# A change to a kernel

A Trainium2 kernel in Tile. Each change is traced through the code before it is run; then its result is given, and at the end why.

## The inputs

From the reference program:

~~~python
D_MODEL = 1024
BATCH = 1
SEQ = 128
DEPTH = 1
DEC_BATCH = 1
DEC_SEQ = 512
PAST_LEN = 128
GRID_W = 64
Q_BLOCK = 128
ROPE_BASE = 10000.0
NORM_EPS = 1e-6
MASK_VALUE = -1e30
LOG_FLOOR = 1e-30
N_MOD = 6
N_BRANCH = 4
BRANCH_W = 512
D_FF = 4 * D_MODEL
HGRN_HEADS = 4
HGRN_DK = 128
HGRN_DV = 128
HGRN_CHUNK = 32
SWA_HEADS = 8
SWA_KV_HEADS = 2
SWA_HEAD_DIM = 64
SWA_WINDOW = 128
MLA_HEADS = 8
MLA_Q_RANK = 256
MLA_KV_RANK = 128
MLA_NOPE = 64
MLA_ROPE = 32
MLA_V = 64
GQA_HEADS = 8
GQA_KV_HEADS = 2
GQA_HEAD_DIM = 64
D_IN = sum(w for _, w in IN_SPLITS)
kernel_name = 'hybrid_diffusion_prefix_trunk_step'
~~~

The reference program's inputs, by name, type and shape:

~~~text
x_prompt: float32 [1, 128, 1024]
x_sample: float32 [1, 512, 1024]
state_hgrn: float32 [1, 1, 2, 4, 128, 128]
cache_swa_k: float32 [1, 1, 128, 2, 64]
cache_swa_v: float32 [1, 1, 128, 2, 64]
cache_mla_ckv: float32 [1, 1, 128, 128]
cache_mla_kr: float32 [1, 1, 128, 32]
cache_gqa_k: float32 [1, 1, 128, 2, 64]
cache_gqa_v: float32 [1, 1, 128, 2, 64]
c: float32 [1, 1024]
c_ctx: float32 [1024]
w_ada: float32 [1, 1024, 6144]
b_ada: float32 [1, 6144]
norm_mix_pre: float32 [1, 1024]
norm_mix_post: float32 [1, 1024]
norm_mlp_pre: float32 [1, 1024]
norm_mlp_post: float32 [1, 1024]
w_in: float32 [1, 1024, 8608]
hgrn_lb_fwd: float32 [1, 512]
hgrn_lb_bwd: float32 [1, 512]
hgrn_norm: float32 [1, 512]
swa_sink: float32 [1, 8]
mla_q_norm: float32 [1, 256]
mla_kv_norm: float32 [1, 128]
mla_w_uq: float32 [1, 256, 768]
mla_w_ukv: float32 [1, 128, 1024]
gqa_q_norm: float32 [1, 64]
gqa_k_norm: float32 [1, 64]
w_branch: float32 [1, 4, 512, 1024]
w_out: float32 [1, 1024, 1024]
w_mlp_in: float32 [1, 1024, 4096]
w_mlp_out: float32 [1, 4096, 1024]
~~~

## The kernel

This version passes the check below. Parts that the changes do not touch are left out, as marked.

~~~python
from contextlib import ExitStack
import numpy as np
import concourse.bass as bass
import concourse.tile as tile
from concourse import mybir
from concourse._compat import with_exitstack
from concourse.masks import make_identity
F32 = mybir.dt.float32
F32R = mybir.dt.float32r
U8 = mybir.dt.uint8
AF = mybir.ActivationFunctionType
ALU = mybir.AluOpType
AX = mybir.AxisListType
PSUM = bass.MemoryType.PSUM
D = 1024
TS = 512
TP = 128
T = TS + TP
NT = T // 128
HALF = T // 2
# ... lines 21 to 24 left out
OFF = {}
_o = 0
for _n, _w in (('hq', 512), ('hff', 512), ('hfb', 512), ('hi', 512), ('hg', 512), ('sq', 512), ('sk', 128),
               ('sv', 128), ('mcq', 256), ('mckv', 128), ('mkr', 32), ('gq', 512), ('gk', 128), ('gv', 128),
               ('gates', 4096)):
# ... lines 30 to 35 stand in the diff
        inv = np.float32(10000.0) ** (-np.arange(nf, dtype=np.float32) / np.float32(nf))
        t = np.arange(TS)
        ang = np.stack([(t // 64).astype(np.float32)[:, None] * inv, (t % 64).astype(np.float32)[:, None] * inv], 1)
        cos = np.cos(ang)[:, :, None, :].repeat(2, 2)
        sin = np.sin(ang)
        sin = np.stack([sin, -sin], 2)
        both = np.stack([cos.reshape(TS, d), sin.reshape(TS, d)], 1).astype(np.float32)
        return both.reshape(4, 128, 2, d).transpose(1, 0, 2, 3)
# ... lines 44 to 54 left out
def trunk(ctx, tc, I, O):
    nc = tc.nc
    V, S, G, PE = nc.vector, nc.scalar, nc.gpsimd, nc.tensor
# ... lines 58 to 69 stand in the diff
        return pss.tile([128, 2, 512], F32, tag="sc", name="sc")
# ... lines 71 to 80 stand in the diff
        return t.rearrange(f"p ({' '.join(names)}) -> p {' '.join(names)}", **dict(zip(names, dims)))
    def small(n=512, name="tk"):
        return tk.tile([128, 512], F32, tag="tk", name=name)[:, 0:n]
    def f(ap):
        return ap.bitcast(F32)
# ... lines 86 to 92 left out
    def rest(out, src, hi):
        V.tensor_tensor(out=out, in0=src, in1=f(hi), op=ALU.subtract)
    ident = cp.tile([128, 128], F32, name="ident")
# ... lines 96 to 118 stand in the diff
    V.tensor_tensor(out=lbr, in0=vcol[:, 32:40], in1=vcol[:, 32:40], op=ALU.subtract)
    S.activation(out=lb, in_=lbr, func=AF.Exp)
    V.reciprocal(out=lbr, in_=lb)
    V.tensor_tensor(out=lb, in0=lb, in1=lbr, op=ALU.mult)
    V.tensor_tensor(out=lb, in0=lb, in1=lb, op=ALU.subtract)
    V.tensor_scalar(out=oml, in0=lb, scalar1=-1.0, scalar2=1.0, op0=ALU.mult, op1=ALU.add)
    csig = cp.tile([128, 16], F32, name="csig")
    S.activation(out=csig, in_=vcol[:, 0:16], func=AF.Sigmoid)
    cpad = cp.tile([128, 8, 32], F32, name="cpad")
    V.memset(cpad, 0.0)
    for g in range(2):
        V.tensor_tensor(out=cpad[:, :, g:g + 1], in0=csig[:, g * 8:g * 8 + 8].unsqueeze(2),
                        in1=vcol[:, g * 8:g * 8 + 8].unsqueeze(2), op=ALU.mult)
    ones12 = cp.tile([1, 32], F32, name="ones12")
# ... lines 133 to 135 left out
    V.memset(pow_half, -0.5)
    def rsqrt_mean(ssq, n, w, out):
# ... lines 138 to 182 stand in the diff
                PE.transpose(out=tp[:, k, :], in_=xn[:, 128 * kk:128 * kk + 128], identity=ident)
            tmp = small(name="ht").rearrange("p (k t) -> p k t", k=4)
# ... lines 185 to 191 left out
    def wtile(rows, k0, c0, n, nk):
        raw = wp.tile([128, 1024], F32, tag="wr", name="wr", bufs=3)
        hi = wp.tile([128, 1024], F32R, tag="wh", name="wh")
# ... lines 195 to 201 stand in the diff
        return v(hi), v(lo)
    def plain(w):
        def rows(k0, nk, c0, n):
            yield slice(0, 128), w[k0 * 128:(k0 + nk) * 128, c0:c0 + n].rearrange("(k p) n -> p k n", p=128)
        return rows
    def wgroup(rows, c0, n, k0=0, nk=8):
        per = min(nk, 1024 // (512 if n > 256 else 256))
        out = []
        for k in range(0, nk, per):
            hi, lo = wtile(rows, k0 + k, c0, n, per)
            out += [(hi[:, j], lo[:, j]) for j in range(per)]
        return out
    def t_block(w, m0, X, evac, halves=((0, HALF), (HALF, HALF)), m=128):
        nk = len(w)
        for t0, tn in halves:
            ps = mm_tile()
            for k in range(nk):
                wh, wl = w[k][0][:, m0:m0 + m], w[k][1][:, m0:m0 + m]
                a, b = X[k][0][:, t0:t0 + tn], X[k][1][:, t0:t0 + tn]
                PE.matmul(out=ps[0:m, 0:tn], lhsT=wh, rhs=a, start=(k == 0), stop=False)
# ... lines 222 to 236 stand in the diff
    for tt in range(NT):
        x = big(F32, D, name="x")
        dma(out=x, in_=x_rows(tt))
        xn = xn_all[tt // 2][:, tt % 2]
        ssq = sm.tile([128, 1], F32, tag="ssq", name="ssq")
        S.activation(out=xn, in_=x, func=AF.Square, accum_out=ssq)
# ... lines 243 to 253 stand in the diff
    V.tensor_copy(out=lev_sb, in_=lev_f)
    dma(out=win_sb, in_=I['k_win'])
    sink_b = cp.tile([128, 8], F32, name="sink_b")
    dma(out=sink_b, in_=I['swa_sink'][0].partition_broadcast(128))
    nsink = cp.tile([128, 8], F32, name="nsink")
    V.tensor_scalar(out=nsink, in0=sink_b, scalar1=-1.0, scalar2=None, op0=ALU.mult)
    OT = {}
# ... lines 261 to 270 stand in the diff
        w = wgroup(w_in, OFF['hq'] + 256 * hp, 256)
        for m in range(2):
            def ev(ps, t0, tn, m=m):
                S.activation(out=q[:, m, t0:t0 + tn], in_=ps, func=AF.Sigmoid)
                V.tensor_tensor(out=q[:, m, t0:t0 + tn], in0=q[:, m, t0:t0 + tn], in1=ps, op=ALU.mult)
            t_block(w, 128 * m, hT, ev)
        fg = big(F32, 2, 2, T, name="hf")
        kk = big(F32, 2, 2, T, name="hk")
        for d, nm in enumerate(('hff', 'hfb')):
            w = wgroup(w_in, OFF[nm] + 256 * hp, 256)
            for m in range(2):
                col = 4 * d + 2 * hp + m
                def ev(ps, t0, tn, m=m, d=d):
                    S.activation(out=fg[:, d, m, t0:t0 + tn], in_=ps, func=AF.Sigmoid)
                    S.activation(out=kk[:, d, m, t0:t0 + tn], in_=ps, func=AF.Sigmoid, scale=-1.0)
# ... lines 286 to 288 left out
                G.tensor_scalar(out=kk[:, d, m], in0=kk[:, d, m], scalar1=oml[:, col:col + 1], scalar2=1.0,
                                op0=ALU.mult, op1=ALU.mult)
# ... lines 291 to 349 stand in the diff
                dma(out=st[:, 2 * d + m, 0], in_=I['state_hgrn'][0, 0, d, hd])
        for d in range(2):
            for m in range(2):
# ... lines 353 to 359 left out
                for j, c in enumerate(need[d]):
                    PE.matmul(out=u[:, 128 * j:128 * j + 128], lhsT=kt[:, j], rhs=hV[:, c, 128 * hd:128 * hd + 128],
                              start=True, stop=True)
# ... lines 363 to 369 stand in the diff
                dma(out=O['state'][0, 0, d, hd], in_=fin)
        for c in range(5):
# ... lines 372 to 386 left out
            tp = tp_tile()
            for m in range(2):
                hd = 2 * hp + m
# ... lines 390 to 423 stand in the diff
        t2 = small(n * d, name="rt")
        xv = x.rearrange("p (n d) -> p n d", d=d)
        G.tensor_tensor(out=t2.rearrange("p (n d) -> p n d", d=d), in0=xv, in1=sin, op=ALU.mult)
        V.tensor_tensor(out=out.rearrange("p (n d) -> p n d", d=d), in0=xv, in1=cos, op=ALU.mult)
# ... lines 428 to 432 left out
    def q_evac(src, Q, hs, t0, tn, scale):
        for a in range(2):
            r, o = slice(64 * a, 64 * a + 64), slice(64 - 64 * a, 128 - 64 * a)
            hi, lo = Q[a][r, hs, t0:t0 + tn], Q[a][o, hs, t0:t0 + tn]
            S.activation(out=hi, in_=src[r], func=AF.Copy, scale=scale)
            V.scalar_tensor_tensor(out=lo, in0=src[r], scalar=scale, in1=f(hi), op0=ALU.mult, op1=ALU.subtract)
    def k_evac(src, K, k0, kn):
        for a in range(2):
# ... lines 441 to 444 left out
            rest(K[r, 2, k0:k0 + kn], src[r], hi)
    def unit(n, c, heads, qt, nk, score, pv_mm, sink=False, bands=None):
# ... lines 447 to 453 stand in the diff
            if W > 512:
                sv = sc[:, :, 0:W // 2]
                pv = Pt[:, i, 0:W].rearrange("p (a n) -> p a n", a=2)
# ... lines 457 to 478 left out
        if sink:
# ... lines 480 to 482 left out
            V.tensor_tensor(out=den, in0=den, in1=es, op=ALU.add)
        V.reciprocal(out=rden, in_=den)
# ... lines 485 to 491 stand in the diff
            for kk in range(kn):
                for i in range(2):
# ... lines 494 to 496 left out
            else:
                V.tensor_copy(out=PT[:, kt:kt + kn], in_=tp[:, 0:kn])
        o = pv_tile()
# ... lines 500 to 511 stand in the diff
        def keys_T(src, k0):
            tp = tp_tile()
# ... lines 514 to 517 left out
        for tt in range(NT):
            ps = tok_block(wk, 256, hT, tt)
            key0 = 128 * (tt + 1)
            S.activation(out=Vt[:, tt + 1], in_=ps[:, 128:256], func=AF.Copy)
# ... lines 522 to 538 stand in the diff
        x = small(w, name="tx")
# ... lines 540 to 560 left out
        PE.matmul(out=out, lhsT=Qa, rhs=Ka, start=True, stop=False)
        PE.matmul(out=out, lhsT=Qa[r], rhs=Klo[r], start=False, stop=True)
    yT = [big(F32, 4, T, name="yT") for _ in range(2)]
    def branch_rows(n, paired):
        w = I['w_branch'][0, n]
        def rows(k0, nk, c0, nn):
            if not paired:
                yield slice(0, 128), w[k0 * 128:(k0 + nk) * 128, c0:c0 + nn].rearrange("(k p) n -> p k n", p=128)
            else:
                for kv in range(2):
# ... lines 571 to 598 stand in the diff
                        V.tensor_tensor(out=y[:, t], in0=ps, in1=g[:, t], op=ALU.mult)
                    else:
                        V.tensor_tensor(out=g[:, t], in0=ps, in1=g[:, t], op=ALU.mult)
                        V.tensor_tensor(out=y[:, t], in0=y[:, t], in1=g[:, t], op=ALU.add)
                    if out is not None:
                        hi, lo = out[kk]
# ... lines 605 to 611 stand in the diff
            for j in range(4):
# ... lines 613 to 626 left out
    Q, K, Vt = gqa_like(1, 'sq', 'sk', I['cache_swa_k'][0, 0], I['cache_swa_v'][0, 0], O['swa_k'], O['swa_v'], None)
# ... lines 628 to 634 stand in the diff
    dma(out=kg_b, in_=I['gqa_k_norm'][0].partition_broadcast(128))
    Q, K, Vt = gqa_like(3, 'gq', 'gk', I['cache_gqa_k'][0, 0], I['cache_gqa_v'][0, 0], O['gqa_k'], O['gqa_v'],
# ... lines 637 to 643 stand in the diff
        qg = small(256, name="mqg")
        kg = small(128, name="mkg")
        dma(out=qg, in_=I['mla_q_norm'][0].partition_broadcast(128))
        dma(out=kg, in_=I['mla_kv_norm'][0].partition_broadcast(128))
# ... lines 648 to 666 left out
        dma(out=cc[:, 0:128], in_=I['cache_mla_ckv'][0, 0])
# ... lines 668 to 676 stand in the diff
            S.activation(out=x[:, 256:384], in_=ps[:, 256:384], func=AF.Square, accum_out=ssq[:, 1:2])
# ... lines 678 to 694 left out
            for j in range(2):
                PE.transpose(out=tp[:, j], in_=x[:, 128 * j:128 * j + 128], identity=ident)
# ... lines 697 to 705 stand in the diff
            for k in range(nk):
                raw = wp.tile([128, 1024], F32, tag="wr", name="wr", bufs=3)
                wd = 8 * (a + b)
                dma(out=raw[:, 0:wd], in_=src[k * 128:(k + 1) * 128])
                hi = wp.tile([128, 1024], F32R, tag="wh", name="wh")
# ... lines 711 to 717 left out
                parts[0].append((hi[:, 0:8 * a], lo[:, 0:8 * a]))
# ... lines 719 to 733 stand in the diff
            Qa = [Qv[:, a] for a in range(2)]
            for j in range(2):
                def ev(ps, t0, tn, j=j):
                    q_evac(ps, Qa, j, t0, tn, MS)
                t_block([(x[0], x[1]) for x in wu['uq'][0]], 128 * (2 * h4 + j), cX, ev)
# ... lines 739 to 745 stand in the diff
                    hi, lo, h2 = (QR[32 * r:32 * r + 32, e, t] for r in range(3))
# ... lines 747 to 753 stand in the diff
                S.activation(out=Vt[:, kt], in_=ps[:, 0:256], func=AF.Copy)
            for j in range(2):
                K = big(F32R, 3, T + 128, name="mK")
                def ev(ps, t0, tn):
                    k_evac(ps, K, t0, tn)
                t_block(wu['ukv'][0], 128 * (2 * h4 + j), kX, ev, halves=((0, 384), (384, 384)))
                for qt in range(5):
# ... lines 761 to 768 left out
                    def pv_mm(out, a, kt, PTa, start, stop):
                        h = 2 * j + a
# ... lines 771 to 821 stand in the diff
                r = sm.tile([128, 1], F32, tag="rstd", name="rstd")
# ... lines 823 to 844 stand in the diff
                ps = tok_block(w, 512, hid, tt)
                ys = y2(tt)[:, 512 * j:512 * j + 512]
                if qd == 0:
# ... lines 848 to 856 stand in the diff
_FULL = {'swa_k': (1, 1, 128, 2, 64), 'swa_v': (1, 1, 128, 2, 64), 'mla_ckv': (1, 1, 128, 128),
# ... lines 858 to 862 left out
    arrays, I = {}, {}
# ... lines 864 to 867 left out
        I[name] = nc.dram_tensor(f"in_{name}", a.shape, mybir.dt.from_np(a.dtype), kind="ExternalInput").ap()
    O = {name: nc.dram_tensor(f"out_{name}", shape, F32, kind="ExternalOutput").ap() for name, shape in _OUTS}
# ... lines 870 to 873 left out
~~~

## The check

Each version is built for the chip and then run in the instruction-level simulator with its race detector on. The run must end, and the outputs must be finite and agree with the reference within bounds. A version can fail by a data race, a semaphore race, a deadlock, NaN or inf, wrong values, a read of memory that it has not written, or a refusal by the build. The simulator fills memory that was never written with NaN and refuses most reads of bytes that still belong to an earlier tile. Tile gives a tile its slot at its first write; tiles of one tag take their slots in the order in which the code first writes them, while other ready work may be reordered; a deadlock over slots is found when the kernel is built.

## Change 1, to the kernel above

~~~diff
--- before.py
+++ after.py
@@ -30,6 +30,8 @@
     OFF[_n] = _o
     _o += _w
 LEVELS = (1, 2, 4, 8, 16, 32, 64)
+SLOTS = 13
+WBUFS = 3
 def shape_constants():
     def rope(d):
         nf = d // 4
@@ -58,12 +60,14 @@
     dma = nc.sync.dma_start
     cp = ctx.enter_context(tc.tile_pool(name="cp", bufs=1))
     sm = ctx.enter_context(tc.tile_pool(name="sm", bufs=6))
-    wp = ctx.enter_context(tc.tile_pool(name="wp", bufs=4))
-    bg = ctx.enter_context(tc.tile_pool(name="bg", bufs=11))
+    wp = ctx.enter_context(tc.tile_pool(name="wp", bufs=WBUFS))
+    bg = ctx.enter_context(tc.tile_pool(name="bg", bufs=SLOTS))
     tk = ctx.enter_context(tc.tile_pool(name="tk", bufs=4))
+    mixers = ExitStack()
+    mc = mixers.enter_context(tc.tile_pool(name="mc", bufs=1))
     psm = ctx.enter_context(tc.tile_pool(name="psm", bufs=2, space=PSUM))
     pss = ctx.enter_context(tc.tile_pool(name="pss", bufs=2, space=PSUM))
-    pst = ctx.enter_context(tc.tile_pool(name="pst", bufs=1, space=PSUM))
+    pst = ctx.enter_context(tc.tile_pool(name="pst", bufs=2, space=PSUM))
     def mm_tile():
         return psm.tile([128, 512], F32, tag="mm", name="mm")
     def sc_tile():
@@ -71,10 +75,10 @@
     def tp_tile():
         return pst.tile([128, 4, 128], F32, tag="tp", name="tp")
     def pv_tile():
-        return pst.tile([128, 512], F32, tag="pv", name="pv")
-    def big(dt, *dims, name="g", pool=None):
+        return pst.tile([128, 512], F32, tag="tp", name="pv")
+    def big(dt, *dims, name="g"):
         n = int(np.prod(dims))
-        t = (pool or bg).tile([128, 2560], dt, tag="g", name=name)[:, 0:n]
+        t = bg.tile([128, 2560], dt, tag="g", name=name)[:, 0:n]
         if len(dims) == 1:
             return t
         names = "abcd"[:len(dims)]
@@ -96,23 +100,24 @@
     make_identity(nc, ident)
     def x_rows(tt):
         return I['x_sample'][0, tt * 128:(tt + 1) * 128, :] if tt < 4 else I['x_prompt'][0]
-    vrows = cp.tile([40, 128], F32, name="vrows")
+    vrows = cp.tile([44, 128], F32, name="vrows")
     for r0, n, ap in ((0, 8, I['c'].rearrange("o (k p) -> (o k) p", p=128)),
                       (8, 8, I['c_ctx'].rearrange("(k p) -> k p", p=128)),
                       (16, 8, I['norm_mix_pre'][0].rearrange("(k p) -> k p", p=128)),
                       (24, 8, I['norm_mlp_pre'][0].rearrange("(k p) -> k p", p=128)),
                       (32, 4, I['hgrn_lb_fwd'][0].rearrange("(k p) -> k p", p=128)),
-                      (36, 4, I['hgrn_lb_bwd'][0].rearrange("(k p) -> k p", p=128))):
+                      (36, 4, I['hgrn_lb_bwd'][0].rearrange("(k p) -> k p", p=128)),
+                      (40, 4, I['hgrn_norm'][0].rearrange("(k p) -> k p", p=128))):
         dma(out=vrows[r0:r0 + n], in_=ap)
-    rope_sb = cp.tile([128, 4 * 2 * 64 + 4 * 2 * 32], F32, name="rope_sb")
-    lev_sb = cp.tile([128, 7, 128], U8, name="lev_sb")
-    win_sb = cp.tile([128, 2, 128], F32, name="win_sb")
+    rope_sb = mc.tile([128, 4 * 2 * 64 + 4 * 2 * 32], F32, name="rope_sb")
+    lev_sb = mc.tile([128, 7, 128], U8, name="lev_sb")
+    win_sb = mc.tile([128, 2, 128], F32, name="win_sb")
     rope64 = rope_sb[:, 0:512].rearrange("p (t c d) -> p t c d", t=4, c=2)
     rope32 = rope_sb[:, 512:768].rearrange("p (t c d) -> p t c d", t=4, c=2)
     vt_ps = tp_tile()
-    PE.transpose(out=vt_ps[:, 0, 0:40], in_=vrows, identity=ident[0:40, 0:40])
-    vcol = cp.tile([128, 40], F32, name="vcol")
-    V.tensor_copy(out=vcol, in_=vt_ps[:, 0, 0:40])
+    PE.transpose(out=vt_ps[:, 0, 0:44], in_=vrows, identity=ident[0:44, 0:44])
+    vcol = cp.tile([128, 44], F32, name="vcol")
+    V.tensor_copy(out=vcol, in_=vt_ps[:, 0, 0:44])
     lb = cp.tile([128, 8], F32, name="lb")
     lbr = cp.tile([128, 8], F32, name="lbr")
     oml = cp.tile([128, 8], F32, name="oml")
@@ -138,45 +143,60 @@
         ms = sm.tile([128, 16], F32, tag="ms", name="ms")
         V.tensor_scalar(out=ms[:, 0:n], in0=ssq, scalar1=1.0 / w, scalar2=EPS, op0=ALU.mult, op1=ALU.add)
         G.tensor_tensor(out=out, in0=ms[:, 0:n], in1=pow_half[:, 0:n], op=ALU.pow)
-    modcol = cp.tile([128, 3, 4, 4, 2], F32, name="modcol")
-    modrow = {}
-    def ada(gr):
-        ps = pv_tile()
-        b = big(F32, 2048, name="bada")
-        dma(out=b[0:1], in_=I['b_ada'][0:1, gr * 2048:(gr + 1) * 2048])
+    modcol = cp.tile([128, 12, 4, 2], F32, name="modcol")
+    def ada_src(k, nk, p, n):
+        return I['w_ada'][0, k * 128:(k + nk) * 128, p * 512:(p + n) * 512].rearrange("(k p) c -> p k c", p=128)
+    def ada_early(pieces):
+        def load(k):
+            if k % 2 == 0:
+                load.w = big(F32, 2, 2, 512, name="wada")
+                for j, p in enumerate(pieces):
+                    dma(out=load.w[:, :, j], in_=ada_src(k, 2, p, 1))
+            return [load.w[:, k % 2, j] for j in range(2)]
+        return ada(pieces, load)
+    def ada_late(p0):
+        def load(k):
+            out = []
+            for j in range(0, 4, 2):
+                w = wp.tile([128, 1024], F32, tag="wr", name="wada2", bufs=3)
+                dma(out=w, in_=ada_src(k, 1, p0 + j, 2)[:, 0])
+                out += [w[:, 0:512], w[:, 512:1024]]
+            return out
+        return ada(range(p0, p0 + 4), load)
+    def ada(pieces, load):
+        n = len(pieces)
+        ps = pst.tile([128, 512], F32, tag="tp", name="adaps")
         for k in range(8):
-            w = big(F32, 2048, name="wada")
-            dma(out=w, in_=I['w_ada'][0, k * 128:(k + 1) * 128, gr * 2048:(gr + 1) * 2048])
-            for j in range(4):
-                PE.matmul(out=ps[32 * j:32 * j + 32, :], lhsT=cpad[:, k, :], rhs=w[:, 512 * j:512 * j + 512],
-                          start=(k == 0), stop=False, tile_position=(0, 32 * j))
-        for j in range(4):
-            PE.matmul(out=ps[32 * j:32 * j + 32, :], lhsT=ones12, rhs=b[0:1, 512 * j:512 * j + 512],
-                      start=False, stop=True, tile_position=(0, 32 * j))
-        row = cp.tile([128, 512], F32, name=f"modrow{gr}", tag="modrow", bufs=2)
-        S.activation(out=row, in_=ps, func=AF.Copy)
-        modrow[gr] = row
+            for j, w in enumerate(load(k)):
+                PE.matmul(out=ps[32 * j:32 * j + 32, :], lhsT=cpad[:, k, :], rhs=w, start=(k == 0), stop=False,
+                          tile_position=(0, 32 * j))
+        for j, p in enumerate(pieces):
+            b = small(name="bada")
+            dma(out=b[0:1], in_=I['b_ada'][0:1, p * 512:(p + 1) * 512])
+            PE.matmul(out=ps[32 * j:32 * j + 32, :], lhsT=ones12, rhs=b[0:1], start=False, stop=True,
+                      tile_position=(0, 32 * j))
+        row = small(name="modrow")
+        S.activation(out=row[0:32 * n], in_=ps[0:32 * n], func=AF.Copy)
         tp = tp_tile()
         for i in range(4):
-            PE.transpose(out=tp[:, i, :], in_=row[:, 128 * i:128 * i + 128], identity=ident)
-        for g in range(2):
-            V.tensor_copy(out=modcol[:, gr, :, :, g].rearrange("p j i -> p i j"),
-                          in_=tp.rearrange("p i (j r) -> p i j r", j=4)[:, :, :, g])
+            PE.transpose(out=tp[:, i, 0:32 * n], in_=row[0:32 * n, 128 * i:128 * i + 128],
+                         identity=ident[0:32 * n, 0:32 * n])
+        for j, p in enumerate(pieces):
+            V.tensor_copy(out=modcol[:, p], in_=tp[:, :, 32 * j:32 * j + 2])
+        return row
     def mcol(which):
-        gr, j = divmod(2 * which, 4)
-        return modcol[:, gr, j:j + 2].rearrange("p j i g -> p (j i) g")
-    def make_scale(which, gain_rows, name):
-        s = cp.tile([128, 8, 2], F32, name=name)
-        gain = vcol[:, gain_rows:gain_rows + 8].unsqueeze(2).to_broadcast([128, 8, 2])
-        V.scalar_tensor_tensor(out=s, in0=mcol(which), scalar=1.0, in1=gain, op0=ALU.add, op1=ALU.mult)
-        return s
+        return modcol[:, 2 * which:2 * which + 2].rearrange("p j i g -> p (j i) g")
+    def make_scale(s, which, gain_rows, half):
+        gain = vcol[:, gain_rows + 4 * half:gain_rows + 4 * half + 4].unsqueeze(2).to_broadcast([128, 4, 2])
+        V.scalar_tensor_tensor(out=s[:, 4 * half:4 * half + 4], in0=mcol(which)[:, 4 * half:4 * half + 4], scalar=1.0,
+                               in1=gain, op0=ALU.add, op1=ALU.mult)
     def new_T(n, name):
         his = [big(F32R, 4, T, name=name + "h") for _ in range(n // 4)]
         los = [big(F32R, 4, T, name=name + "l") for _ in range(n // 4)]
         return his, los, [(his[k // 4][:, k % 4], los[k // 4][:, k % 4]) for k in range(n)]
-    def to_hT(xn, tt, scale, shift, his, los):
+    def to_hT(xn, tt, scale, shift, his, los, k4s=(0, 1)):
         g = 0 if tt < 4 else 1
-        for k4 in range(2):
+        for k4 in k4s:
             tp = tp_tile()
             for k in range(4):
                 kk = 4 * k4 + k
@@ -195,7 +215,10 @@
         lo = wp.tile([128, 1024], F32R, tag="wl", name="wl")
         v = lambda t: t[:, 0:nk * n].rearrange("p (k n) -> p k n", k=nk)
         for part, src in rows(k0, nk, c0, n):
-            dma(out=v(raw)[part], in_=src)
+            dst = v(raw)[part]
+            if len(src.shape) < 3 or len(dst.shape) < 3:
+                dst = dst.rearrange("p (a d) -> p a d", d=src.shape[-1])
+            dma(out=dst, in_=src)
         m = nk * n
         copy_r(G, hi[:, 0:m], raw[:, 0:m])
         rest(lo[:, 0:m], raw[:, 0:m], hi[:, 0:m])
@@ -222,15 +245,24 @@
                 PE.matmul(out=ps[0:m, 0:tn], lhsT=wh, rhs=b, start=False, stop=False)
                 PE.matmul(out=ps[0:m, 0:tn], lhsT=wl, rhs=a, start=False, stop=(k == nk - 1))
             evac(ps[0:m, 0:tn], t0, tn)
-    def tok_block(w, n, X, tt):
+    def tok_block(w, n, X, tt, ps=None, start=True, stop=True):
         nk = len(w)
-        ps = mm_tile()
+        ps = mm_tile() if ps is None else ps
         for k in range(nk):
             a, b = X[k][0][:, 128 * tt:128 * tt + 128], X[k][1][:, 128 * tt:128 * tt + 128]
-            PE.matmul(out=ps[:, 0:n], lhsT=a, rhs=w[k][0], start=(k == 0), stop=False)
+            PE.matmul(out=ps[:, 0:n], lhsT=a, rhs=w[k][0], start=(start and k == 0), stop=False)
             PE.matmul(out=ps[:, 0:n], lhsT=a, rhs=w[k][1], start=False, stop=False)
-            PE.matmul(out=ps[:, 0:n], lhsT=b, rhs=w[k][0], start=False, stop=(k == nk - 1))
+            PE.matmul(out=ps[:, 0:n], lhsT=b, rhs=w[k][0], start=False, stop=(stop and k == nk - 1))
         return ps
+    def tok_group(rows, c0, n, X, halfway=lambda half: None):
+        a, b, c = sc_tile(), sc_tile(), mm_tile()
+        banks = [a[:, 0], a[:, 1], b[:, 0], b[:, 1], c]
+        for half in range(2):
+            halfway(half)
+            w = wgroup(rows, c0, n, k0=4 * half, nk=4)
+            for tt in range(NT):
+                tok_block(w, n, X[4 * half:4 * half + 4], tt, ps=banks[tt], start=(half == 0), stop=(half == 1))
+        return banks
     w_in = plain(I['w_in'][0])
     h_hi, h_lo, hT = new_T(8, "hT")
     xn_all = [big(F32, 2, D, name="xn01"), big(F32, 2, D, name="xn23"), big(F32, 1, D, name="xn4")]
@@ -243,11 +275,17 @@
         r = sm.tile([128, 1], F32, tag="rstd", name="rstd")
         rsqrt_mean(ssq, 1, D, r)
         V.tensor_scalar(out=xn, in0=x, scalar1=r, scalar2=None, op0=ALU.mult)
-    ada(0)
-    s1 = make_scale(1, 16, "s1")
+    s1 = cp.tile([128, 8, 2], F32, name="s1")
     sh1 = mcol(0)
+    hV = big(F32, NT, 512, name="hV")
+    def early(half):
+        ada_early((half, 2 + half))
+        make_scale(s1, 1, 16, half)
+        for tt in range(NT):
+            to_hT(xn_all[tt // 2][:, tt % 2], tt, s1, sh1, h_hi, h_lo, (half,))
+    hv_ps = tok_group(w_in, OFF['hi'], 512, hT, early)
     for tt in range(NT):
-        to_hT(xn_all[tt // 2][:, tt % 2], tt, s1, sh1, h_hi, h_lo)
+        S.activation(out=hV[:, tt], in_=hv_ps[tt], func=AF.Copy)
     dma(out=rope_sb, in_=I['k_rope'])
     lev_f = big(F32, 7, 128, name="lev_f")
     dma(out=lev_f, in_=I['k_lev'])
@@ -261,10 +299,10 @@
     def new_o(n):
         his, los, X = new_T(4, "o")
         OT[n] = (his[0], los[0], X)
-    def o_evac(n, c0, cn, t0, src):
-        hi = OT[n][0][:, c0:c0 + cn, t0:t0 + 128]
+    def o_evac(n, c, t0, src):
+        hi = OT[n][0][:, c, t0:t0 + 128]
         S.activation(out=hi, in_=src, func=AF.Copy)
-        rest(OT[n][1][:, c0:c0 + cn, t0:t0 + 128], src, hi)
+        rest(OT[n][1][:, c, t0:t0 + 128], src, hi)
     def hgrn_project(hp):
         qa = big(F32, 4, T, name="qA")
         q = qa[:, 0:2]
@@ -291,59 +329,49 @@
             V.tensor_scalar(out=fg[:, d], in0=fg[:, d], scalar1=LOG_FLOOR, scalar2=None, op0=ALU.max)
         return qa, fg, kk
     def hgrn_core(hp, qa, fg, kk, hV, hG, hx):
-        N = 2 * T
         fl = lambda t: t.rearrange("p m t -> p (m t)")
         q = qa[:, 0:2]
         A = fl(qa[:, 2:4]).rearrange("p (i t) -> p i t", t=128)
-        QPt = big(F32, 2, 2, T, name="QP", pool=hx)
+        QPt = hx.tile([128, 2, 2, T], F32, tag="QP", name="QP")
         QP = [QPt[:, d] for d in range(2)]
         for d in range(2):
             V.tensor_tensor(out=QP[d], in0=q, in1=fg[:, d], op=ALU.mult)
         KR = [kk[:, d] for d in range(2)]
-        P = [fl(fg[:, d]) for d in range(2)]
-        pt = big(F32, 2, 1280, name="Pt", pool=hx)
-        groups = ((0, 8), (8, 2))
-        for i0, n in groups:
+        P = [[fg[:, d, m] for m in range(2)] for d in range(2)]
+        for m in range(2):
             sc = sc_tile()
             L = sc.rearrange("p a (b t) -> p (a b) t", t=128)
-            for i in range(n):
-                m, c = divmod(i0 + i, 5)
+            for c in range(5):
                 for d in range(2):
-                    PE.matmul(out=L[:, i, :], lhsT=KR[d][:, m, 128 * c:128 * c + 128],
+                    PE.matmul(out=L[:, c, :], lhsT=KR[d][:, m, 128 * c:128 * c + 128],
                               rhs=q[:, m, 128 * c:128 * c + 128], start=(d == 0), stop=(d == 1))
-            V.tensor_tensor(out=A[:, i0:i0 + n], in0=L[:, 0:n], in1=ident.unsqueeze(1).to_broadcast([128, n, 128]),
+            V.tensor_tensor(out=A[:, 5 * m:5 * m + 5], in0=L[:, 0:5], in1=ident.unsqueeze(1).to_broadcast([128, 5, 128]),
                             op=ALU.mult)
-        off = 0
         for li, h in enumerate(LEVELS):
-            for i0, n in groups:
+            nb = 64 // h
+            nn = T // (2 * h)
+            for m in range(2):
                 sc = sc_tile()
                 L = sc.rearrange("p a (b t) -> p (a b) t", t=128)
-                for i in range(n):
-                    m, c = divmod(i0 + i, 5)
-                    for d in range(2):
-                        sel = 1 - d
+                for d in range(2):
+                    sel = 1 - d
+                    for c in range(5):
                         rhs = QP[d][:, m, 128 * c:128 * c + 128].rearrange("p (n a h) -> p n a h", a=2, h=h)[:, :, sel]
-                        out = L[:, i].rearrange("p (n a h) -> p n a h", a=2, h=h)[:, :, sel]
+                        out = L[:, c].rearrange("p (n a h) -> p n a h", a=2, h=h)[:, :, sel]
                         PE.matmul(out=out, lhsT=KR[d][:, m, 128 * c:128 * c + 128], rhs=rhs, start=True, stop=True)
-                V.copy_predicated(out=A[:, i0:i0 + n], mask=lev_sb[:, li:li + 1].to_broadcast([128, n, 128]),
-                                  data=L[:, 0:n])
-            nn = N // (2 * h)
-            newP = []
-            for d in range(2):
-                pv = P[d].rearrange("p (n a) -> p n a", a=2)
-                qv = fl(QP[d]).rearrange("p (n a h) -> p n a h", a=2, h=h)
-                kv = fl(KR[d]).rearrange("p (n a h) -> p n a h", a=2, h=h)
-                s, o = 1 - d, d
-                bc = lambda x: x.unsqueeze(2).to_broadcast([128, nn, h])
-                V.tensor_tensor(out=qv[:, :, s], in0=qv[:, :, s], in1=bc(pv[:, :, o]), op=ALU.mult)
-                G.tensor_tensor(out=kv[:, :, o], in0=kv[:, :, o], in1=bc(pv[:, :, s]), op=ALU.mult)
-                np_ = pt[:, d, off:off + nn]
-                V.tensor_tensor(out=np_, in0=pv[:, :, 0], in1=pv[:, :, 1], op=ALU.mult)
-                newP.append(np_)
-            off += nn
-            P = newP
+                for d in range(2):
+                    pv = P[d][m].rearrange("p (n a h) -> p n a h", a=2, h=h)[:, :, :, (h - 1) * d]
+                    qv = QP[d][:, m].rearrange("p (n a h) -> p n a h", a=2, h=h)
+                    kv = KR[d][:, m].rearrange("p (n a h) -> p n a h", a=2, h=h)
+                    s, o = 1 - d, d
+                    bc = lambda x: x.unsqueeze(2).to_broadcast([128, nn, h])
+                    V.tensor_tensor(out=qv[:, :, s], in0=qv[:, :, s], in1=bc(pv[:, :, o]), op=ALU.mult)
+                    G.tensor_tensor(out=kv[:, :, o], in0=kv[:, :, o], in1=bc(pv[:, :, s]), op=ALU.mult)
+                    V.tensor_tensor(out=pv[:, :, d], in0=pv[:, :, 0], in1=pv[:, :, 1], op=ALU.mult)
+                V.copy_predicated(out=A[:, 5 * m:5 * m + 5], mask=lev_sb[:, li:li + 1].to_broadcast([128, 5, 128]),
+                                  data=L[:, 0:5])
         need = {0: [0, 1, 2, 4], 1: [3, 2, 1, 4]}
-        st = big(F32, 4, 4, 128, name="St", pool=hx)
+        st = hx.tile([128, 4, 4, 128], F32, tag="St", name="St")
         for d in range(2):
             for m in range(2):
                 hd = 2 * hp + m
@@ -363,7 +391,7 @@
                 s0 = st[:, 2 * d + m]
                 for j in range(3):
                     c = need[d][j]
-                    V.scalar_tensor_tensor(out=s0[:, j + 1], in0=s0[:, j], scalar=P[d][:, 5 * m + c:5 * m + c + 1],
+                    V.scalar_tensor_tensor(out=s0[:, j + 1], in0=s0[:, j], scalar=P[d][m][:, 128 * c + 127 * d:128 * c + 127 * d + 1],
                                            in1=u[:, 128 * j:128 * j + 128], op0=ALU.mult, op1=ALU.add)
                 fin = small(128, name="fin")
                 S.activation(out=fin, in_=u[:, 384:512], func=AF.Copy)
@@ -390,34 +418,27 @@
                 V.scalar_tensor_tensor(out=on[:, m], in0=po[:, 128 * m:128 * m + 128], scalar=r[:, m:m + 1],
                                        in1=hG[:, c, 128 * hd:128 * hd + 128], op0=ALU.mult, op1=ALU.mult)
                 PE.transpose(out=tp[:, m], in_=on[:, m], identity=ident)
-            o_evac(0, 2 * hp, 2, 128 * c, tp[:, 0:2])
-    with tc.tile_pool(name="hx", bufs=3) as hx:
-        hV = big(F32, NT, 512, name="hV")
-        w = wgroup(w_in, OFF['hi'], 512)
-        for tt in range(NT):
-            ps = tok_block(w, 512, hT, tt)
-            S.activation(out=hV[:, tt], in_=ps, func=AF.Copy)
+            for m in range(2):
+                hd = 2 * hp + m
+                gain = vcol[:, 40 + hd:41 + hd]
+                hi, lo = (OT[0][i][:, hd, 128 * c:128 * c + 128] for i in range(2))
+                S.activation(out=hi, in_=tp[:, m], func=AF.Copy, scale=gain)
+                V.scalar_tensor_tensor(out=lo, in0=tp[:, m], scalar=gain, in1=f(hi), op0=ALU.mult, op1=ALU.subtract)
+    with tc.tile_pool(name="hx", bufs=1) as hx:
         qfk = hgrn_project(0)
-        hn_b = small(name="hn_b")
-        dma(out=hn_b, in_=I['hgrn_norm'][0].partition_broadcast(128))
         hG = big(F32, NT, 512, name="hG")
-        w = wgroup(w_in, OFF['hg'], 512)
-        for tt in range(NT):
-            ps = tok_block(w, 512, hT, tt)
-            S.activation(out=hG[:, tt], in_=ps, func=AF.Sigmoid)
-            V.tensor_tensor(out=hG[:, tt], in0=hG[:, tt], in1=ps, op=ALU.mult)
-            G.tensor_tensor(out=hG[:, tt], in0=hG[:, tt], in1=hn_b, op=ALU.mult)
+        for c2 in range(2):
+            w = wgroup(w_in, OFF['hg'] + 256 * c2, 256)
+            for tt in range(NT):
+                ps = tok_block(w, 256, hT, tt)
+                g = hG[:, tt, 256 * c2:256 * c2 + 256]
+                S.activation(out=g, in_=ps[:, 0:256], func=AF.Sigmoid)
+                V.tensor_tensor(out=g, in0=g, in1=ps[:, 0:256], op=ALU.mult)
         new_o(0)
         hgrn_core(0, *qfk, hV, hG, hx)
         qfk = hgrn_project(1)
         hgrn_core(1, *qfk, hV, hG, hx)
-    scope = {}
-    def open_scope(name):
-        if scope:
-            scope.pop('ctx').close()
-        scope['ctx'] = ExitStack()
-        scope['at'] = scope['ctx'].enter_context(tc.tile_pool(name=name, bufs=2))
-    open_scope("at1")
+    at = mixers.enter_context(tc.tile_pool(name="at", bufs=2))
     def rope(x, n, d, tt, table, out, perm=False):
         cos = table[:, tt, 0].unsqueeze(1).to_broadcast([128, n, d])
         sin = table[:, tt, 1].unsqueeze(1).to_broadcast([128, n, d])
@@ -447,7 +468,7 @@
         negm = sm.tile([128, 2], F32, tag="negm", name="negm")
         den = sm.tile([128, 2], F32, tag="den", name="den")
         rden = sm.tile([128, 2], F32, tag="rden", name="rden")
-        Pt = scope['at'].tile([128, 2, 640], F32, tag="P", name="P")
+        Pt = at.tile([128, 2, 640], F32, tag="P", name="P")
         W = nk * 128
         for i in range(2):
             sc = sc_tile()
@@ -485,7 +506,7 @@
         for i in range(2):
             G.tensor_scalar(out=Pt[:, i, 0:W], in0=Pt[:, i, 0:W], scalar1=rden[:, i:i + 1], scalar2=1.0,
                             op0=ALU.mult, op1=ALU.mult)
-        PT = scope['at'].tile([128, 5, 2, 128], F32, tag="PT", name="PT")
+        PT = at.tile([128, 5, 2, 128], F32, tag="PT", name="PT")
         for j, kt in enumerate(range(0, nk, 2)):
             kn = min(2, nk - kt)
             tp = tp_tile().rearrange("p (k i) t -> p k i t", i=2)
@@ -500,12 +521,12 @@
         for kt in range(nk):
             for a in range(2):
                 pv_mm(o[64 * a:64 * a + 64, 0:128], a, kt, PT[:, kt, a], kt == 0, kt == nk - 1)
-        o_evac(n, c, 1, 128 * qt, o[:, 0:128].unsqueeze(1))
+        o_evac(n, c, 128 * qt, o[:, 0:128])
     def gqa_like(n, qn, kn, ck, cv, ok, ov_, norm):
         new_o(n)
         Q = [big(F32R, 4, T, name=f"Q{a}") for a in range(2)]
         K = big(F32R, 3, T + 128, name="K")
-        Vt = scope['at'].tile([128, 6, 128], F32, tag="Vt", name="Vt", bufs=1)
+        Vt = mc.tile([128, 6, 128], F32, tag="Vt", name="Vt")
         ctxk = small(128, name="ctxk")
         dma(out=ctxk, in_=ck.rearrange("t k d -> t (k d)"))
         dma(out=Vt[:, 0], in_=cv.rearrange("t k d -> t (k d)"))
@@ -522,17 +543,23 @@
             if tt == 4:
                 dma(out=ov_, in_=Vt[:, 5])
             keys_T(prepare(tt, ps, 2, norm and norm[1], ok), key0)
-        wq = wgroup(w_in, OFF[qn], 512)
-        for tt in range(NT):
-            ps = tok_block(wq, 512, hT, tt)
-            x = prepare(tt, ps, 8, norm and norm[0], None)
-            xp = small(name="qperm")
-            S.activation(out=xp.rearrange("p (j a d) -> p a j d", j=4, a=2), in_=x.rearrange("p (a j d) -> p a j d", a=2, j=4),
-                         func=AF.Copy)
-            tp = tp_tile()
-            for j in range(4):
-                PE.transpose(out=tp[:, j], in_=xp[:, 128 * j:128 * j + 128], identity=ident)
-            q_evac(tp, Q, slice(0, 4), 128 * tt, 128, 0.125)
+        def q_cols(c0, j2):
+            def rows(k0, nk, _, n):
+                src = I['w_in'][0, k0 * 128:(k0 + nk) * 128, c0:c0 + 512].rearrange(
+                    "(k p) (a j d) -> p k j a d", p=128, a=2, j=4)
+                for k in range(nk):
+                    for j in range(2):
+                        yield (slice(0, 128), k, slice(128 * j, 128 * j + 128)), src[:, k, 2 * j2 + j]
+            return rows
+        for j2 in range(2):
+            wq = wgroup(q_cols(OFF[qn], j2), 0, 256)
+            for tt in range(NT):
+                ps = tok_block(wq, 256, hT, tt)
+                x = prepare(tt, ps, 4, norm and norm[0], None)
+                tp = tp_tile()
+                for j in range(2):
+                    PE.transpose(out=tp[:, j], in_=x[:, 128 * j:128 * j + 128], identity=ident)
+                q_evac(tp[:, 0:2], Q, slice(2 * j2, 2 * j2 + 2), 128 * tt, 128, 0.125)
         return Q, K, Vt
     def prepare(tt, ps, nh, gain, dram):
         w = nh * 64
@@ -571,28 +598,25 @@
                     r0 = kv * 256 + k0 * 64
                     yield slice(64 * kv, 64 * kv + 64), w[r0:r0 + nk * 64, c0:c0 + nn].rearrange("(k p) n -> p k n", p=64)
         return rows
-    def gate_group(n, c4, dst):
-        w = wgroup(w_in, OFF['gates'] + n * 1024 + c4 * 512, 512)
-        for m in range(4):
-            def ev(ps, t0, tn, m=m):
-                S.activation(out=dst(m)[:, t0:t0 + tn], in_=ps, func=AF.Sigmoid)
-            t_block(w, 128 * m, hT, ev)
-    def merge(n, paired, sig=None, out=None):
+    def gates(n):
+        sig = [big(F32, 4, T, name="sig") for _ in range(2)]
+        for c2 in range(4):
+            w = wgroup(w_in, OFF['gates'] + n * 1024 + c2 * 256, 256)
+            for m in range(2):
+                def ev(ps, t0, tn, kk=2 * c2 + m):
+                    S.activation(out=sig[kk // 4][:, kk % 4, t0:t0 + tn], in_=ps, func=AF.Copy)
+                t_block(w, 128 * m, hT, ev)
+            if c2 % 2:
+                g = sig[c2 // 2]
+                S.activation(out=g, in_=g, func=AF.Sigmoid)
+        return sig
+    def merge(n, paired, sig, out=None):
         rows = branch_rows(n, paired)
         for c2 in range(4):
-            if sig is None:
-                w = wgroup(w_in, OFF['gates'] + n * 1024 + c2 * 256, 256)
             wb = wgroup(rows, c2 * 256, 256, nk=4)
             for m in range(2):
                 kk = 2 * c2 + m
-                if sig is None:
-                    g = scope['at'].tile([128, T], F32, tag="gt", name="gt")
-                    def ev(ps, t0, tn, g=g):
-                        S.activation(out=g[:, t0:t0 + tn], in_=ps, func=AF.Sigmoid)
-                    t_block(w, 128 * m, hT, ev)
-                else:
-                    g = sig[kk // 4][:, kk % 4]
-                y = yT[kk // 4][:, kk % 4]
+                g, y = sig[kk // 4][:, kk % 4], yT[kk // 4][:, kk % 4]
                 def ev(ps, t0, tn, kk=kk, g=g, y=y):
                     t = slice(t0, t0 + tn)
                     if n == 0:
@@ -605,7 +629,7 @@
                         S.activation(out=hi[:, t], in_=y[:, t], func=AF.Copy)
                         rest(lo[:, t], y[:, t], hi[:, t])
                 t_block(wb, 128 * m, OT[n][2], ev)
-    merge(0, False)
+    merge(0, False, gates(0))
     def run_gqa(n, Q, K, Vt, tiles, sink, bands):
         for qt in range(5):
             ks = tiles(qt)
@@ -628,7 +652,7 @@
     swa_tiles = lambda qt: [5] if qt == 4 else [0] + [b + 1 for b in range(max(0, qt - 1), min(4, qt + 2))]
     swa_bands = lambda qt: {0: (256, 1, False), 1: (128, 0, True), 2: (128, 0, True), 3: (128, 0, False), 4: None}[qt]
     run_gqa(1, Q, K, Vt, swa_tiles, True, swa_bands)
-    merge(1, True)
+    merge(1, True, gates(1))
     qg_b = cp.tile([128, 64], F32, name="qg_b")
     kg_b = cp.tile([128, 64], F32, name="kg_b")
     dma(out=qg_b, in_=I['gqa_q_norm'][0].partition_broadcast(128))
@@ -637,7 +661,7 @@
                         (qg_b, kg_b))
     full_tiles = lambda qt: [5] if qt == 4 else [0, 1, 2, 3, 4]
     run_gqa(3, Q, K, Vt, full_tiles, False, lambda qt: None)
-    merge(3, True)
+    merge(3, True, gates(3))
     def mla():
         n = 2
         MS = 96.0 ** -0.5
@@ -668,9 +692,9 @@
         dma(out=cc[:, 128:160], in_=I['cache_mla_kr'][0, 0])
         ckv_T(cc[:, 0:128], 0)
         kr_T(cc[:, 128:160], 0)
-        w = wgroup(w_in, OFF['mcq'], 416)
+        banks = tok_group(w_in, OFF['mcq'], 416, hT)
         for tt in range(NT):
-            ps = tok_block(w, 416, hT, tt)
+            ps = banks[tt]
             x = small(name="mtx")
             ssq = sm.tile([128, 2], F32, tag="ssq2", name="ssq2")
             S.activation(out=x[:, 0:256], in_=ps[:, 0:256], func=AF.Square, accum_out=ssq[:, 0:1])
@@ -697,9 +721,7 @@
             hi = cq[:, 0, :, 128 * tt:128 * tt + 128]
             S.activation(out=hi, in_=tp[:, 0:2], func=AF.Copy)
             rest(cq[:, 1, :, 128 * tt:128 * tt + 128], tp[:, 0:2], hi)
-        sig = [big(F32, 4, T, name="sig") for _ in range(2)]
-        for c4 in range(2):
-            gate_group(n, c4, lambda m: sig[c4][:, m])
+        sig = gates(n)
         wu = {}
         for nm, src, nk, a, b in (('uq', I['mla_w_uq'][0], 2, 64, 32), ('ukv', I['mla_w_ukv'][0], 1, 64, 64)):
             parts = ([], [])
@@ -719,15 +741,18 @@
                 parts[1].append((hi[:, 8 * a:8 * (a + b)], lo[:, 8 * a:8 * (a + b)]))
             wu[nm] = parts
         new_o(n)
-        qr = scope['at'].tile([128, NT, 256], F32, tag="qr", name="qr", bufs=1)
+        qv = big(F32, 2560, name="qv")
+        qrs = qv[:, 0:1024].rearrange("p (t c) -> p t c", t=4)
+        qrp = small(256, name="qrp")
+        qr = [qrs[:, tt] for tt in range(4)] + [qrp]
         for tt in range(NT):
             ps = tok_block(wu['uq'][1], 256, cX, tt)
             if tt < 4:
                 x = small(256, name="qtx")
                 S.activation(out=x, in_=ps[:, 0:256], func=AF.Copy)
-                rope(x, 8, 32, tt, rope32, qr[:, tt])
+                rope(x, 8, 32, tt, rope32, qr[tt])
             else:
-                S.activation(out=qr[:, tt], in_=ps[:, 0:256], func=AF.Copy)
+                S.activation(out=qr[tt], in_=ps[:, 0:256], func=AF.Copy)
         for h4 in range(2):
             Q = [big(F32R, 4, T, name="mQ")]
             Qv = Q[0].rearrange("p (a j) t -> p a j t", a=2)
@@ -739,7 +764,7 @@
             QR = big(F32R, 4, T, name="QR")
             for tt in range(NT):
                 tp = tp_tile()
-                PE.transpose(out=tp[:, 0], in_=qr[:, tt, 128 * h4:128 * h4 + 128], identity=ident)
+                PE.transpose(out=tp[:, 0], in_=qr[tt][:, 128 * h4:128 * h4 + 128], identity=ident)
                 for e in range(4):
                     src = tp[32 * e:32 * e + 32, 0]
                     t = slice(128 * tt, 128 * tt + 128)
@@ -747,7 +772,7 @@
                     S.activation(out=hi, in_=src, func=AF.Copy, scale=MS)
                     S.activation(out=h2, in_=src, func=AF.Copy, scale=MS)
                     V.scalar_tensor_tensor(out=lo, in0=src, scalar=MS, in1=f(hi), op0=ALU.mult, op1=ALU.subtract)
-            Vt = scope['at'].tile([128, 6, 256], F32, tag="mV", name="mV", bufs=1)
+            Vt = qv[:, 1024:2560].rearrange("p (t c) -> p t c", t=6)
             wv = [(x[0][:, 256 * h4:256 * h4 + 256], x[1][:, 256 * h4:256 * h4 + 256]) for x in wu['ukv'][1]]
             for kt in range(6):
                 ps = tok_block(wv, 256, kX, kt)
@@ -771,51 +796,56 @@
                         PE.matmul(out=out, lhsT=Vt[:, ks[kt], 64 * h:64 * h + 64], rhs=PTa, start=start, stop=stop)
                     unit(n, 2 * h4 + j, (0, 1), qt, len(ks), score, pv_mm)
         return sig
-    open_scope("at2")
-    sig = mla()
-    y_hi, y_lo, yX = new_T(8, "yX")
-    merge(2, False, sig, yX)
-    scope['ctx'].close()
-    ada(1)
-    ada(2)
-    mx = ctx.enter_context(tc.tile_pool(name="mx", bufs=2))
-    def gate_rows(gr, j0, post):
-        gpost = mx.tile([128, D], F32, tag="xn", name="gpost")
+    def gate_rows(row, j0, post):
+        gpost = big(F32, D, name="gpost")
         dma(out=gpost, in_=post.partition_broadcast(128))
-        t = big(F32, 2, D, name=f"G{gr}")
+        t = big(F32, 2, D, name="G")
         for g in range(2):
             for j in range(2):
                 ps = mm_tile()
                 r = 32 * (j0 + j) + g
-                PE.matmul(out=ps, lhsT=ident[:, r:r + 1].to_broadcast([128, 128]), rhs=modrow[gr], start=True, stop=True)
+                PE.matmul(out=ps, lhsT=ident[:, r:r + 1].to_broadcast([128, 128]), rhs=row, start=True, stop=True)
                 V.tensor_tensor(out=t[:, g, 512 * j:512 * j + 512], in0=ps, in1=gpost[:, 512 * j:512 * j + 512], op=ALU.mult)
         return t
-    G1 = gate_rows(1, 0, I['norm_mix_post'][0])
-    s2 = make_scale(4, 24, "s2")
+    sig = mla()
+    G1 = gate_rows(ada_late(4), 0, I['norm_mix_post'][0])
+    G2 = gate_rows(ada_late(8), 2, I['norm_mlp_post'][0])
+    s2 = cp.tile([128, 8, 2], F32, name="s2")
     sh2 = mcol(3)
-    x1t = [big(F32, 2, D, name="x1") for _ in range(2)] + [mx.tile([128, 1, D], F32, tag="x1e", name="x1e", bufs=1)]
-    y2t = [big(F32, 2, D, name="y2") for _ in range(2)] + [mx.tile([128, 1, D], F32, tag="y2e", name="y2e", bufs=1)]
-    x1 = lambda tt: x1t[tt // 2][:, tt % 2]
-    y2 = lambda tt: y2t[tt // 2][:, tt % 2]
+    for half in range(2):
+        make_scale(s2, 4, 24, half)
+    y_hi, y_lo, yX = new_T(8, "yX")
+    merge(2, False, sig, yX)
+    mixers.close()
+    mx = ctx.enter_context(tc.tile_pool(name="mx", bufs=2))
+    def rows_of(tag):
+        t = [big(F32, 2, D, name=tag) for _ in range(2)] + [mx.tile([128, 1, D], F32, tag=tag, name=tag, bufs=1)]
+        return lambda tt: t[tt // 2][:, tt % 2]
+    x1 = rows_of("x1")
     wo = plain(I['w_out'][0])
-    for tt in range(NT):
-        dma(out=x1(tt), in_=x_rows(tt))
     h_hi, h_lo, hT = new_T(8, "h2T")
-    def finish(y, tt, Grow, out):
-        ssq = sm.tile([128, 1], F32, tag="ssq", name="ssq")
-        junk = mx.tile([128, D], F32, tag="xn", name="junk")
-        S.activation(out=junk, in_=y, func=AF.Square, accum_out=ssq)
+    def finish_half(y, tt, j, Grow, ssq):
+        c = slice(512 * j, 512 * j + 512)
+        junk = mx.tile([128, 512], F32, tag="junk", name="junk", bufs=1)
+        S.activation(out=junk, in_=y[:, c], func=AF.Square, accum_out=ssq[:, j:j + 1])
+        V.tensor_tensor(out=y[:, c], in0=y[:, c], in1=Grow[:, 0 if tt < 4 else 1, c], op=ALU.mult)
+    def finish(y, ssq, x):
         r = sm.tile([128, 1], F32, tag="rstd", name="rstd")
-        rsqrt_mean(ssq, 1, D, r)
-        V.scalar_tensor_tensor(out=y, in0=y, scalar=r, in1=Grow[:, 0 if tt < 4 else 1], op0=ALU.mult, op1=ALU.mult)
-        V.tensor_tensor(out=out, in0=x1(tt), in1=y, op=ALU.add)
+        V.tensor_tensor(out=r, in0=ssq[:, 0:1], in1=ssq[:, 1:2], op=ALU.add)
+        rsqrt_mean(r, 1, D, r)
+        for j in range(2):
+            c = slice(512 * j, 512 * j + 512)
+            V.scalar_tensor_tensor(out=y[:, c], in0=y[:, c], scalar=r, in1=x[:, c], op0=ALU.mult, op1=ALU.add)
+    ssqs = cp.tile([128, 2, NT, 2], F32, name="ssqs")
     for j in range(2):
-        w = wgroup(wo, 512 * j, 512)
+        banks = tok_group(wo, 512 * j, 512, yX)
         for tt in range(NT):
-            ps = tok_block(w, 512, yX, tt)
-            S.activation(out=y2(tt)[:, 512 * j:512 * j + 512], in_=ps, func=AF.Copy)
+            S.activation(out=x1(tt)[:, 512 * j:512 * j + 512], in_=banks[tt], func=AF.Copy)
+            finish_half(x1(tt), tt, j, G1, ssqs[:, 0, tt])
             if j == 1:
-                finish(y2(tt), tt, G1, x1(tt))
+                x = mx.tile([128, D], F32, tag="x", name="x", bufs=1)
+                dma(out=x, in_=x_rows(tt))
+                finish(x1(tt), ssqs[:, 0, tt], x)
                 ssq = sm.tile([128, 1], F32, tag="ssq", name="ssq")
                 xn = mx.tile([128, D], F32, tag="xn", name="xn")
                 S.activation(out=xn, in_=x1(tt), func=AF.Square, accum_out=ssq)
@@ -823,22 +853,22 @@
                 rsqrt_mean(ssq, 1, D, r)
                 V.tensor_scalar(out=xn, in0=x1(tt), scalar1=r, scalar2=None, op0=ALU.mult)
                 to_hT(xn, tt, s2, sh2, h_hi, h_lo)
-    G2 = gate_rows(2, 2, I['norm_mlp_post'][0])
     w1, w2 = plain(I['w_mlp_in'][0]), plain(I['w_mlp_out'][0])
+    y2 = rows_of("y2")
     NQ = 8
     for qd in range(NQ):
-        w = wgroup(w1, qd * 512, 512)
         hhi, hlo, hid = new_T(4, "hid")
         for m in range(4):
             hi, lo = hid[m]
             def ev(ps, t0, tn, hi=hi, lo=lo):
-                r = mx.tile([128, HALF], F32, tag="relu", name="relu")
-                S.activation(out=r, in_=ps, func=AF.Relu)
-                sq = mx.tile([128, HALF], F32, tag="relu2", name="relu2")
-                V.tensor_tensor(out=sq, in0=r, in1=r, op=ALU.mult)
+                sq = mx.tile([128, HALF], F32, tag="relu2", name="relu2", bufs=3)
+                S.activation(out=sq, in_=ps, func=AF.Relu)
+                V.tensor_tensor(out=sq, in0=sq, in1=sq, op=ALU.mult)
                 S.activation(out=hi[:, t0:t0 + tn], in_=sq, func=AF.Copy)
                 rest(lo[:, t0:t0 + tn], sq, hi[:, t0:t0 + tn])
-            t_block(w, 128 * m, hT, ev)
+            if m % 2 == 0:
+                w = wgroup(w1, qd * 512 + 128 * m, 256)
+            t_block(w, 128 * (m % 2), hT, ev)
         for j in range(2):
             w = wgroup(w2, 512 * j, 512, k0=4 * qd, nk=4)
             for tt in range(NT):
@@ -848,9 +878,14 @@
                     S.activation(out=ys, in_=ps, func=AF.Copy)
                 else:
                     V.tensor_tensor(out=ys, in0=ps, in1=ys, op=ALU.add)
-                if qd == NQ - 1 and j == 1:
-                    finish(y2(tt), tt, G2, y2(tt))
-                    dma(out=O['y_sample'][0, tt * 128:(tt + 1) * 128, :] if tt < 4 else O['y_prompt'][0], in_=y2(tt))
+                if qd == NQ - 1:
+                    finish_half(y2(tt), tt, j, G2, ssqs[:, 1, tt])
+                    if j == 1:
+                        finish(y2(tt), ssqs[:, 1, tt], x1(tt))
+                        dst = O['y_sample'][0, tt * 128:(tt + 1) * 128, :] if tt < 4 else O['y_prompt'][0]
+                        for jj in range(2):
+                            c = slice(512 * jj, 512 * jj + 512)
+                            dma(out=dst[:, c], in_=y2(tt)[:, c])
 _OUTS = (('y_prompt', (1, 128, 1024)), ('y_sample', (1, 512, 1024)), ('state', (1, 1, 2, 4, 128, 128)),
          ('swa_k', (128, 128)), ('swa_v', (128, 128)), ('mla_ckv', (128, 128)), ('mla_kr', (128, 32)),
          ('gqa_k', (128, 128)), ('gqa_v', (128, 128)))
~~~

### Trace

1. Hunks in diff order.
- Constants SLOTS=13, WBUFS=3. `wp` goes from 4 to 3 buffers and `bg` from 11 to 13. New pool `mc` and ExitStack `mixers`. `pst` becomes 2 buffers of the one tag "tp".
- `vrows` grows from 40 to 44 rows and `vcol` from 40 to 44 columns. The rope, level and window tables move to `mc`.
- `ada` is rewritten by 512-column pieces. `modcol` is [128,12,4,2]. `make_scale` and `to_hT` work per half.
- `wtile` reshapes its DMA destination. `tok_block` takes a bank and flags. `tok_group` is new.
- hV, `o_evac` and `hgrn_core` change: P is kept in place in `fg`, one m at a time, with QP and St as own tags of `hx`. The gain is applied at evacuation.
- The single pool `at`, `q_cols`, and `gates`/`merge`.
- In mla: `tok_group`, `qv` holding qr and Vt, and `qrp`.
- Tail: `gate_rows`, `rows_of`, `finish_half`/`finish`, `relu2`, and the output DMA split in two.

2. PSUM banks. psm 2, pss 2×2 = 4, pst 2: eight, the number the Trainium skill gives. adaps, tp and pv are all [128,512] fp32, one bank each.

3. SBUF bytes per partition, mixer phase.
- bg 13×10240 = 133120; wp 9×4096 = 36864; tk 8192; mc 3072+896+1024+3072 = 8064; at 2×5120+2×5120 = 20480. Sum 206720.
- The same parts before: bg 112640, wp (3+4+4)×4096 = 45056, tk 8192, modrow 4096, tables 4992, at2 20480+5120+6144 = 31744. Sum 206720, equal.
- The rest grows by `vcol` 160→176 and `ssqs` 80, about 128 bytes after padding.
- The usable figure is about 208 KiB, leaving about 6,100. Printed cp tiles come to about 3.8 KB. Printed sm tags at six buffers come to about 1.6 KB, and some sm tags are in left-out lines. It appears to fit, with a few hundred bytes uncertain.
- hx (18432) is smaller than at. mx is 4096+4096+8192+2048+3840+4096 = 26368, below mc+at = 28544.

4. Pool order. Within SBUF, `mc` is opened after tk, hx opens and closes, `at` opens, and `mixers.close()` closes at and then mc. That nests. The PSUM pools opened in between belong to another memory.

5. Slots of `bg`.
- Start: xn 3, hT 4, plus transient x or wada; then hV. Project adds 3, hG 1, o 2: hT 4 + hV + hG + 3 + 2 = 11.
- gqa: hT 4, yT 2, o 2, Q 2, K 1 = 11. Gates come after Q and K end, so 10.
- mla: after `gates(n)` hT is dead. yT 2, sig 2, o 2, qv, Q, QR, K make 10, plus the latents of left-out lines (cq and others). The old code held the same set without qv in 11 slots, which suggests at most 12 here; three latents would make exactly 13. If no slot is free, the second K waits for the first K's last score, which comes earlier in the code.
- Then yT 2, sig 2, o 2, G 2, yX 4 = 12. w_out: yX 4, G 2, x1 2, h2T 4 = 12. MLP: h2T 4, G2, x1 2, y2 2, hid 2+2 = 13. No cycle.

6. Does WBUFS=3 deadlock? A group with n=256 and nk=8 has per=4, so two tiles. n=512 or 416 with nk=4 has per=2, so two tiles. In mla `wu` holds uq 2 + ukv 1 = 3 until h4=1, and no `wgroup` is called in between: `sig = gates(n)` stands before it and `merge(2, ...)` after. `ada_late` uses only "wr", whose raw tiles are already consumed. Closed.

7. `tok_group`. Five banks: a[:,0], a[:,1], b[:,0], b[:,1], c. Half 0 sets start only at k=0. Half 1 has start False and stops at its last k. Between halves `early(1)` writes only tag "tp". Each open group has its own bank, so no first matmul clears another's bits. Both sc slots are held until evacuation, and the loops that evacuate take only tp. No hang.

8. ada pieces.
- `early(0)` takes pieces (0,2) and `early(1)` takes (1,3). `modcol[:, p]` is filled from `tp[:, :, 32*j:32*j+2]`, [128,4,2] on both sides.
- s1's first half reads `mcol(1)[:, 0:4]`, which is piece 2, written by then. Shift reads piece 0, with the indexing inside `to_hT` left out.
- With n=2, rows 0–63 of `row` are written and transposed through `ident[0:64,0:64]`, so nothing unwritten is read.
- `ada_late(4)` gives 4–7: gate pieces 4,5 at j0=0, shift 6,7 = mcol(3). `ada_late(8)` gives scale 8,9 = mcol(4), gate 10,11 at j0=2. With four pieces all 128 rows of `row` exist for the selector matmul in `gate_rows`.

9. `hgrn_core`: are the in-place aggregates at the right element?
- At h=1 the index (h-1)*d is 0; pairs multiply into `pv[:, :, d]`. For d=0 the product lies at element 0 of the pair, for d=1 at element 1.
- At h=2 the reads are element 0 of each half (d=0) or element 1 (d=1): exactly those places. At h=64 the result is at 128c or 128c+127, the index of the state update `128 * c + 127 * d`.
- nn = 640/(2h): 320 first, 5 last. The product is written after both multiplies that read pv. The GpSimd read against the Vector write is an ordinary tile dependency, which Tile orders by semaphore.
- L's five chunks are fully written, d=0 filling sel 1 and d=1 sel 0, before `copy_predicated` reads them. QP is changed after the matmuls in code order, and per-m data are disjoint.
- QP copies `q * fg` before fg is altered. No printed later line needs raw fg.

10. Gain. `vcol[:, 40+hd]` holds hgrn_norm[128hd+p]. After the transpose, channels are on partitions, so a per-partition scale matches the old row product. The Trainium skill allows a [128,1] scale in ACTIVATE. The Vector residual has one PSUM tensor input and an SBUF pointer scalar: legal.

11. `q_cols`. For local k, head pair j, the destination is `v(raw)[:, k, 128j:128j+128]`, 2-D, so it is reshaped to [128,2,64] with d=64. The source `src[:, k, 2*j2+j]` is [128,2,64]: a=0 then a=1, the old permutation. Four k by two j fill 1024 columns. `q_evac` writes Q slices 2*j2 to 2*j2+2 from `tp[:, 0:2]`. Shapes agree, and both j2 trips cover all four.

12. `qv`: qr at 0:1024 (4×256), Vt at 1024:2560 (6×256), disjoint. qr for tt=4 sits in `qrp`, one of four tk slots, held through the h4 loop. qtx and rt need two more; three remain. h4=1 rewrites Vt after the earlier pv matmuls, a tracked hazard.

13. `gates`: raw copies fill four kk slots, and the Sigmoid over the whole tile comes at c2=1 and 3, after t0 and tn cover all 640 columns. `merge` then reads sig. Copy followed by Sigmoid in place is the same value.

14. Tail. Square accumulates raw y by halves before the G product. `r` sums the two, and y*G*r + x equals the old expression. Both `ssqs` columns are written before `finish` reads them. x1 stays live as the final residual. In the MLP, m=0 loads columns 0–255 of the group and m=2 loads 256–511, with m0 = 128*(m%2). The output DMA's two halves cover 1024.

15. No fault follows from the printed lines. The riskiest new access is the strided in-place P; `V.tensor_tensor(out=pv[:, :, d], ...)` together with the index `(h - 1) * d` closes it. What remains open is the narrow SBUF total of step 3 (build refusal) and the unseen latent tiles of step 5. The forecast is a pass.

Verdict before the run: it passes the check (chance of passing: 80 in 100).

### Result

The version passed the check.

## Why change 1 passed

A near version deadlocked:

~~~text
DeadlockException: Deadlock detected!
Tile wh_11384 (needed by I-11387, InstTensorScalarPtr from kernel.py::92) is waiting for a slot of tag 'wh' (without tag= or offset=, a tile's tag is its name) of pool 'wp' (bufs=3); all of that tag's slots are held by wh_11366, wh_11372, wh_11378.
Tile wr_11713 (needed by I-11716, InstDMACopy from kernel.py::221) is waiting for a slot of tag 'wr' (without tag= or offset=, a tile's tag is its name) of pool 'wp' (bufs=3); all of that tag's slots are held by wr_11383, wr_11631, wr_11637.
[cut]
~~~

From that version to this one:

~~~diff
--- before.py
+++ after.py
@@ -858,5 +858,4 @@
     NQ = 8
     for qd in range(NQ):
-        w = wgroup(w1, qd * 512, 512)
         hhi, hlo, hid = new_T(4, "hid")
         for m in range(4):
@@ -868,5 +867,7 @@
                 S.activation(out=hi[:, t0:t0 + tn], in_=sq, func=AF.Copy)
                 rest(lo[:, t0:t0 + tn], sq, hi[:, t0:t0 + tn])
-            t_block(w, 128 * m, hT, ev)
+            if m % 2 == 0:
+                w = wgroup(w1, qd * 512 + 128 * m, 256)
+            t_block(w, 128 * (m % 2), hT, ev)
         for j in range(2):
             w = wgroup(w2, 512 * j, 512, k0=4 * qd, nk=4)
~~~

The weight pool is where this change could most easily break: `WBUFS = 3` cuts tags "wh" and "wl" from four slots to three, and `wgroup` returns every tile before a matmul reads any of them.

The rule comes from the code: `per = min(nk, 1024 // (512 if n > 256 else 256))`. With eight k-blocks, n = 512 gives per = 2 and four tiles; n = 256 gives per = 4 and two.

The near version called `wgroup(w1, qd * 512, 512)`. Its fourth tile fits the message: wh_11384 waits while wh_11366, wh_11372 and wh_11378 hold all three slots. Those three are read again by every later `t_block` call, whose groups wait for one of the two `mm` slots, held by groups that also need the fourth, so none can be released. The second wait likely follows: wr_11383, probably the raw half of the stuck tile, stays held along with two later raws.

The passing version loads `wgroup(w1, qd * 512 + 128 * m, 256)` at m = 0 and 2, two tiles each, and uses `128 * (m % 2)` inside them. The other printed groups with n above 256 use nk=4 and also make two tiles. The tightest case is mla, whose `wu` holds 2 + 1 = 3 hi tiles, with no `wgroup` call until `merge(2, False, sig, yX)`. The near version got no program, so nothing reached a chip.

The trace in hindsight. The forecast was right. Step 6 decided it: two tiles for n=256 with nk=8, two for n=512 or 416 with nk=4, and three in `wu`. Step 14 supplies the MLP half-loads that make that rule apply there, though it does not name the slot count as their purpose. Recounted sums hold: 206720 bytes before and after, 18432 for hx, 26368 for mx, and 13 big slots in the MLP, where G2 is one tile.

Step 3 left a few hundred bytes open and step 5 guessed at the latent tiles from left-out lines; step 8 left the shift indexing unseen. The pass settles that the space suffices, the slots do not deadlock and the outputs agree with the reference within bounds.

To carry over. When a change cuts a pool's buffers, count for each call how many tiles of one tag are written before the first can be released; here eight k-blocks at width 512 need four tiles and at width 256 only two, against three slots.
